# A change to a kernel

A Trainium2 kernel in raw Bass. Each change is traced through the code before it is run; then its result is given, and at the end why.

## The inputs

From the reference program:

~~~python
D_MODEL = 1024
BATCH = 1
SEQ = 512
DEPTH = 1
CHUNK = 64
EPS = 1e-6
SSM_WIDTH = 512
SSM_GROUP = 16
SSM_GROUPS = SSM_WIDTH // SSM_GROUP
SSM_STATE = 64
DT_MIN = 1e-3
DT_MAX = 1e-1
ATT_HEADS = 8
HEAD_DIM = 128
ATT_WIDTH = ATT_HEADS * HEAD_DIM
Q_BLOCK = 128
N_BRANCHES = 2
IN_SPLITS = (
    SSM_WIDTH,
    SSM_WIDTH + ATT_WIDTH,
    SSM_WIDTH + 2 * ATT_WIDTH,
    SSM_WIDTH + 3 * ATT_WIDTH,
    SSM_WIDTH + 3 * ATT_WIDTH + ATT_HEADS,
    SSM_WIDTH + 3 * ATT_WIDTH + ATT_HEADS + D_MODEL,
)
IN_COLS = SSM_WIDTH + 3 * ATT_WIDTH + ATT_HEADS + N_BRANCHES * D_MODEL
PEER_HEADS = 8
PEER_KEYS = 128
PEER_EXPERTS = PEER_KEYS * PEER_KEYS
PEER_QUERY = 256
PEER_HALF = PEER_QUERY // 2
PEER_TOPK = 16
TOKEN_BLOCK = 128
DEPTH_2 = 2
ROPE_THETA = 10000.0
NORM_EPS = 1e-6
A_HEADS = 8
A_NOPE = 64
A_ROPE = 32
A_KV_RANK = 128
A_V_DIM = 64
A_SCALE = (A_NOPE + A_ROPE) ** -0.5
IDX_HEADS = 8
IDX_DIM = 64
TOPK_MAX = 256
B_HEADS = 4
B_QK_DIM = 64
C_HEADS = 16
def setup_inputs(seed=0):
    out = dict(first_inputs(seed))
    for name, value in second_inputs(seed + 1).items():
        if name != "x":
            out[name + "_2"] = value
    return out
def setup_inputs(seed=0):
    import zlib
    import numpy as np
    out = dict(_drawn_inputs(seed))
    spreads = {}
    factors = {'mix_norm_g': 4.815,
     'ssm_a_re': 64.0,
     'ssm_a_im': 3.64,
     'ssm_log_step': 3.778,
     'ssm_b_re': 4.8,
     'ssm_b_im': 4.864,
     'ssm_c_re': 4.852,
     'ssm_c_im': 4.911,
     'q_norm_g': 8.0,
     'k_norm_g': 8.0,
     'ffn_norm_g': 6.378,
     'norm_mix_2': 4.899,
     'norm_ffn_2': 5.333,
     'norm_final_2': 8.112,
     'ev_kv_gain_2': 8.0,
     'ev_lambda_2': 4.304,
     'ev_subln_2': 22.32,
     'od_cmp_pe_2': 12.622}
    for name, (base, spread) in spreads.items():
        noise = np.random.default_rng([zlib.crc32(name.encode()), seed]).standard_normal(out[name].shape)
        drawn = base * np.exp(spread * noise) if base else spread * noise
        out[name] = __import__('jax').numpy.asarray(drawn.astype(out[name].dtype))
    for name, factor in factors.items():
        out[name] = (out[name] * factor).astype(out[name].dtype)
    return out
~~~

## The kernel

This version passes the check below. Parts that the changes do not touch are left out, as marked.

~~~python
import math
from collections import namedtuple
from contextlib import ExitStack, nullcontext
import numpy as np
import concourse.bass as bass
from concourse import mybir
F32 = mybir.dt.float32
BF16 = mybir.dt.bfloat16
F32R = mybir.dt.float32r
U32 = mybir.dt.uint32
ALU = mybir.AluOpType
ACT = mybir.ActivationFunctionType
AX = mybir.AxisListType
P = 128
T = 512
TT = T // P
D = 1024
KD = D // P
# ... lines 19 to 21 left out
SSM_W, SSM_H, SSM_G, SSM_S = 512, 16, 32, 64
PAIRS = SSM_G // 2
SSM_T = SSM_W // P
FOX_H = 8
PEER_H, PEER_K, TOPK = 8, 128, 16
SLOTS = PEER_H * TOPK
DSA_H, DSA_SEL = 8, T // 4
DIFF_H = 4
# ... lines 30 to 33 left out
D_FF = 2816
KF = D_FF // P
LINE, FIRST_FREE = 512, 16512
# ... lines 37 to 39 left out
    def __init__(self, sem):
        self.sem = sem
        self.n = 0
# ... lines 43 to 50 left out
    def __init__(self, eng, tally, turn=None, per=0, tick=None):
        self.eng, self.tally, self.turn, self.per, self.tick = eng, tally, turn, per, tick
        self.base = tally.n
        self.k = 0
# ... lines 55 to 76 left out
def rounded(ap):
    return ap.bitcast(F32R)
def high_half(nc, high, whole):
    return nc.scalar.activation(rounded(high), whole, ACT.Copy)
def low_half(eng, low, whole, high):
    return eng.tensor_tensor(rounded(low), whole, high, ALU.subtract)
def spin(c, bank, n):
    for _ in range(n):
        c.nc.tensor.matmul(c.ps[:, bank, :], c.mask_ident[:, :], c.mask_causal[:, :].unsqueeze(1).to_broadcast([P, TT, P]), start=True, stop=True)
def product(nc, out, w_high, w_low, x_high, x_low, start, stop, **more):
    nc.tensor.matmul(out, rounded(w_high), rounded(x_low), start=start, stop=False, **more)
    nc.tensor.matmul(out, rounded(w_high), rounded(x_high), start=False, stop=False, **more)
    return nc.tensor.matmul(out, rounded(w_low), rounded(x_high), start=False, stop=stop, **more)
class Core:
    def __init__(self, nc, ctx, ins):
        self.nc, self.ctx, self.ins = nc, ctx, ins
        self.names, self.used = 0, FIRST_FREE
        self.gains, self.rstd_rows, self.eps = (self.sbuf(ctx, n, [P, wide]) for n, wide in (("next_gains", KD), ("rstd_rows", TT), ("eps", 1)))
        self.xT = self.sbuf(ctx, "xT", [P, KD, T], at_line=True)
        self.w_ring = self.sbuf(ctx, "w_ring", [P, W_SLOTS, W_SLOT])
        self.h = Halves(self.sbuf(ctx, "h_high", [P, KD, T]), self.sbuf(ctx, "h_low", [P, KD, T]))
        self.sum_squares, self.rstd = self.sbuf(ctx, "sum_squares", [P, T]), self.sbuf(ctx, "rstd", [P, T])
# ... lines 99 to 103 left out
        self.ps = ctx.enter_context(nc.psum_tensor("ps", [P, 8, T], F32))
        self.w_halves = Halves(self.sbuf(ctx, "w_high", [P, 2, W_SLOT]), self.sbuf(ctx, "w_low", [P, 2, W_SLOT]))
        self.more_halves = None
        self.early_high, self.early_low = Tally(self.sem("early_high")), Tally(self.sem("early_low"))
        self.gains_in = Tally(self.sem("gains_in"))
        self.rows_in = [Tally(self.sem(f"rows_in{b}")) for b in range(2)]
        self.w_in = [Tally(self.sem(f"w_in{b}")) for b in range(W_SLOTS)]
        self.dve_step = Tally(self.sem("dve_step"))
        self.dve_tick, self.pool_tick, self.sp_tick, self.act_tick = self.sem("dve_tick"), self.sem("pool_tick"), self.sem("sp_tick"), self.sem("act_tick")
    def sbuf(self, ctx, name, shape, dt=F32, at_line=False):
# ... lines 114 to 120 left out
    def halves(self, ctx, name, shape):
        return Halves(ctx.sbuf(f"{name}_high", shape, at_line=True), ctx.sbuf(f"{name}_low", shape, at_line=True))
    def sem(self, name):
        self.names += 1
        return self.nc.alloc_semaphore(f"{name}_{self.names}")
    def stage(self):
        return Stage(self)
class Stage:
    def __init__(self, core):
        self.core, self.used = core, core.used
        self.memory = ExitStack()
        self.sems = []
# ... lines 133 to 139 left out
        self.core.used = self.used
    def sbuf(self, name, shape, dt=F32, at_line=False):
        return self.core.sbuf(self.memory, name, shape, dt, at_line)
    def sem(self, name):
        self.sems.append(self.core.sem(name))
        return self.sems[-1]
class Norm:
    def __init__(self, c, ctx, gain, dest, rstd=None, squares=None):
        self.c, self.gain, self.dest = c, gain, dest
        self.gains = ctx.sbuf("gains", [P, KD])
        self.rstd = ctx.sbuf("rstd", [P, T]) if rstd is None else rstd
        self.halves = isinstance(dest, Halves)
        self.squared_x = ctx.sbuf("squares", [P, KD, T]) if squares is None else squares
        self.whole = self.squared_x if self.halves else dest
        self.gain_in, self.squared, self.summed, self.inverted, self.rooted, self.normed, self.high, self.low = (
            ctx.sem(n) for n in ("gain_in", "squared", "summed", "inverted", "rooted", "normed", "x_high", "x_low"))
    def load(self, sp):
        sp.dma_start(self.gains[:, :], self.gain.rearrange("(k p) -> p k", p=P), allow_slow_non_contiguous=True).then_inc(self.gain_in, 16)
# ... lines 158 to 160 left out
    def sum(self, pe):
# ... lines 162 to 167 left out
    def root(self, act):
        act.wait_ge(self.summed, 1)
        self.c.nc.scalar.activation(self.rstd[:, :], self.c.ps[:, 7, :], ACT.Sqrt, bias=self.c.eps[:, 0:1], scale=1.0 / D).then_inc(self.rooted, 1)
    def split(self, act):
        if self.halves:
            for k in range(KD):
                act.wait_ge(self.normed, k + 1)
                high_half(self.c.nc, self.dest.high[:, k, :], self.whole[:, k, :]).then_inc(self.high, 1)
    def apply(self, dve):
        v = self.c.nc.vector
        dve.wait_ge(self.rooted, 1)
        v.reciprocal(self.rstd[:, :], self.rstd[:, :]).then_inc(self.inverted, 1)
        dve.wait_ge(self.gain_in, 16)
        dve.wait_ge(self.inverted, 1)
        def rest(k):
            dve.wait_ge(self.high, k + 1)
            low_half(v, self.dest.low[:, k, :], self.whole[:, k, :], self.dest.high[:, k, :]).then_inc(self.low, 1)
        for k in range(KD):
            v.scalar_tensor_tensor(self.whole[:, k, :], self.c.xT[:, k, :], self.gains[:, k:k + 1], self.rstd[:, :], ALU.mult, ALU.mult).then_inc(self.normed, 1)
            if self.halves and k >= 1:
                rest(k - 1)
        if self.halves:
            rest(KD - 1)
        dve.wait_ge(self.normed, KD)
# ... lines 192 to 201 stand in the diff
        sp.dma_start(self.c.gains[:, :], self.gain.rearrange("(k p) -> p k", p=P), allow_slow_non_contiguous=True).then_inc(self.gains_in, 16)
    def clear(self, dve):
        dve.sem_inc(self.summed, self.ring)
        self.c.nc.vector.memset(self.c.sum_squares[:, :], 0.0).then_inc(self.cleared, 1)
        dve.wait_ge(self.cleared, 1)
    def of_tile(self, i, b):
        n = i * self.tiles + b
        return n, (slice(None), bass.ds(n, 1) if not isinstance(n, int) else slice(n, n + 1))
    def act_tile(self, act, i, b):
# ... lines 211 to 214 left out
        if self.split:
            c.nc.scalar.activation(rounded(tile_of(c.h.high, i, self.tiles, b)), x, ACT.Identity, scale=c.gains[column]).then_inc(self.high, 1)
        hold(act, self.summed, n + 1, c.act_tick)
        c.nc.scalar.activation(self.squares[:, b % self.ring, :], x, ACT.Square).then_inc(self.squared, 1)
        if not self.split:
            hold(act, self.squared, n + 1, c.act_tick)
            c.nc.scalar.activation(tile_of(self.plain, i, self.tiles, b), x, ACT.Identity, scale=c.gains[column]).then_inc(self.high, 1)
# ... lines 222 to 238 left out
class Late:
    def __init__(self, c, ctx, wide=True, rows=False):
        self.c, self.wide, self.rows = c, wide, rows
        self.summed, self.rooted, self.inverted = (ctx.sem(n) for n in ("rstd_summed", "rstd_rooted", "rstd_inverted"))
        self.n = wide + rows
    def sum(self, pe):
# ... lines 245 to 251 left out
    def root(self, act):
# ... lines 253 to 258 left out
    def invert(self, dve):
# ... lines 260 to 269 left out
class Weights:
    def __init__(self, turns, per_turn, source, kt=KD, parts=1, can_split=2):
        self.turns, self.per_turn, self.source, self.parts = turns, per_turn, source, parts
        self.kt = [kt] * per_turn if isinstance(kt, int) else kt
        self.pieces = [len(source(0, b)) for b in range(per_turn)]
        self.base = None
        self.split, self.split_at, self.can_split = 0, 0, min(per_turn, can_split)
    def first_in(self, c, b):
        return c.w_in[b].sem, self.base[b] + 16 * self.pieces[b]
    def half_slots(self, b):
        return (b,)
    def halves(self, c, b):
        of, at = (c.w_halves, b) if b < 2 else (c.more_halves, b - 2)
        return [buf[:, at, 0:self.kt[b] * P] for buf in of]
    def flat(self, c, b):
        return [*self.halves(c, b), c.w_ring[:, b, 0:self.kt[b] * P]]
    def slot(self, buf, b):
        return buf[:, b, 0:self.kt[b] * P].rearrange("p (k n) -> p k n", n=P)
    def load(self, c, sp, i, b):
        for place, view in self.source(i, b):
            sp.dma_start(self.slot(c.w_ring, b)[place], view).then_inc(c.w_in[b].sem, 16)
    def ring_slots(self, b):
        return (b,)
# ... lines 293 to 299 left out
class SplitAhead:
    def __init__(self, c, ahead, n, pieces=1):
        self.c, self.w, self.pieces = c, ahead, pieces
        tiles = 0 if ahead is None else min(n, ahead.can_split)
        self.n = tiles * pieces
        self.base = c.early_high.n
        self.made = 0
# ... lines 307 to 315 left out
    def piece(self, n):
        flat = self.w.flat(self.c, n // self.pieces)
        wide, at = flat[0].shape[-1] // self.pieces, n % self.pieces
        return [buf[:, at * wide:(at + 1) * wide] for buf in flat]
    def high(self, act):
        high, _, whole = self.piece(self.made)
        act.wait_ge(*self.w.first_in(self.c, self.made // self.pieces))
        high_half(self.c.nc, high, whole).then_inc(self.c.early_high.sem, 1)
        self.made += 1
    def low(self, eng, of):
        for n in range(self.n):
            eng.wait_ge(self.c.early_high.sem, self.base + n + 1)
            high, low, whole = self.piece(n)
            low_half(of, low, whole, high).then_inc(self.c.early_low.sem, 1)
Programs = namedtuple("Programs", "sync gpsimd tensor scalar vector slots_free tile_free")
# ... lines 331 to 370 left out
                one.vector(dve)
def projection(c, ctx, w, evacuate, rhs=None, ahead=None, whole=None, before={}, after={}, norm=None, between={}, unrolled=(), alternate=False,
               behind=None, wait_x=None, first_bank=0, own_halves=False, behind_tile={}, tail=None, ahead_by_dve=False, followed=False):
    nc = c.nc
    rhs = c.h if rhs is None else rhs
    rhs = rhs if isinstance(rhs, list) else [rhs] * w.per_turn
# ... lines 377 to 383 stand in the diff
        ahead.count(c)
    lag = 1 if per_turn > 2 else 0
    split_ahead = SplitAhead(c, ahead, per_turn - lag, 2 if ahead_by_dve else 1)
    def ready(i, b):
        return i * per_turn + (per_turn + b + 1)
    def freed(i, b):
        return i * per_turn + (b + 1)
    def turn_loop(eng, body, first=0, last=turns):
# ... lines 392 to 398 left out
        at = 0
# ... lines 400 to 430 left out
    def gpsimd(pool):
        if "pool" in before:
            before["pool"](pool)
        def body(i, first=0):
            for b in range(first, per_turn):
                pool.wait_ge(high, i * per_turn + (b + 1))
                high_of, low_of, raw = w.flat(c, b)
# ... lines 438 to 447 left out
    def tensor(pe):
# ... lines 449 to 455 left out
        def body(i):
            for b in range(per_turn):
                part, bank = b % parts, first_bank + b // parts + (per_turn // parts * (i % 2) if alternate else 0)
# ... lines 459 to 461 left out
                w_high, w_low = (buf.rearrange("p (k n) -> p k n", n=P) for buf in w.halves(c, b))
# ... lines 463 to 579 left out
    def slots_free(act):
        act.wait_ge(mm_done, freed(turns, per_turn - 1))
# ... lines 582 to 584 left out
ALL = (slice(None), slice(None), slice(None))
def columns(w, turns, per_turn, col0=0):
    view = w.rearrange("(k p) n -> p k n", p=P)
    def source(i, b):
        at = i * (per_turn * P) + (col0 + b * P)
        return [(ALL, view[:, :, bass.ds(at, P)])]
    return Weights(turns, per_turn, source, view.shape[1])
def tile_of(buf, i, per_turn, b):
    return buf[:, i * per_turn + b, :]
def project_copy(c, w, dest, ahead=None, before={}, after={}, norm=None, between={}, **more):
    nc = c.nc
    def act(eng, i, wait_tile, bank_free, split):
        for b in range(w.per_turn):
            wait_tile(b)
            nc.scalar.activation(tile_of(dest, i, w.per_turn, b), c.ps[:, b, :], ACT.Copy).then_inc(bank_free, 1)
            split(b)
    project(c, w, {"act": act}, ahead=ahead, before=before, after=after, norm=norm, between=between, **more)
def project_scaled(c, w, dest, ahead=None, before={}, behind_tile={}):
    nc = c.nc
    assert w.turns == 1
    def act(eng, i, wait_tile, bank_free, split):
        for b in range(w.per_turn):
            split(b)
    def dve(eng, i, wait_tile, bank_free):
        for b in range(w.per_turn):
# ... lines 610 to 622 stand in the diff
                d = tile_of(dest, i, tiles, b)
                nc.vector.tensor_tensor(d, d, c.ps[:, first_bank + b + (tiles * (i % 2) if alternate else 0), :], ALU.add).then_inc(bank_free, w.parts)
                if feed is not None:
                    feed.dve_tile(eng, i, b)
        def act(eng, i, wait_tile, bank_free, split):
            for b in range(tiles):
                for part in range(w.parts):
                    split(b * w.parts + part)
                hold(eng, bank_free, i * w.per_turn + (w.per_turn + (b + 1) * w.parts), c.act_tick)
                feed.act_tile(eng, i, b)
        if feed is None:
            how = dict(evacuate={"dve": dve}, before=before)
        else:
            how = dict(evacuate={"act": act, "dve": dve}, before={**before, "sp": feed.load, "dve": feed.clear}, after={"dve": feed.end})
        if whole is not None:
            how["before"] = {**how["before"], "pe": lambda pe: spin(c, 6, 6)}
        if first is None or next_gain is not None:
            how["tail"] = (6, 16)
        how.update(rhs=rhs, ahead=ahead, whole=whole, unrolled=unrolled if alternate or first is None else "all", alternate=alternate)
        if first is None:
# ... lines 643 to 685 stand in the diff
def rotation(c, ctx, w, tables, scales, dest, ahead=None, before={}, after={}, beside=None, unturned=None, dims=None, inside={}, **more):
    nc = c.nc
    per_turn = w.per_turn
    moved = None if dims is None else ctx.sbuf("moved", [P, per_turn, T])
    copied, swapped, scaled = ctx.sem("copied"), ctx.sem("swapped"), ctx.sem("scaled")
    table = tables if callable(tables) else lambda i, b: tables[b]
    turned = lambda i, b: unturned is None or i * per_turn + b < unturned
    by_pe = lambda i, b: dims is not None and dims[i * per_turn + b] != 64
    swaps_before = lambda i, b: sum(by_pe(0, x) for x in range(i * per_turn + b)) if dims is not None else 0
    quarters = [(slice(32 * q, 32 * q + 32), slice(32 * (q ^ 1), 32 * (q ^ 1) + 32)) for q in range(4)]
    def act(eng, i, wait_tile, bank_free, split):
        for b in range(per_turn):
            wait_tile(b)
            if turned(i, b):
                if by_pe(i, b):
                    nc.scalar.activation(moved[:, b, :], c.ps[:, b, :], ACT.Copy).then_inc(copied, 1)
# ... lines 702 to 715 left out
    def dve(eng, i, wait_tile, bank_free):
        for b in range(per_turn):
# ... lines 718 to 721 left out
            scale = scales(i, b) if callable(scales) else scales[b]
# ... lines 723 to 726 left out
            part = c.ps[:, 4 + b, :]
# ... lines 728 to 734 left out
ROWS_N = 256
class RowWeights:
    per_turn = 2
    def __init__(self, w, outputs, buffers=None, first=ROWS_N):
        self.split, self.split_at, self.can_split = 0, 0, 1
        self.view = w.rearrange("(k p) n -> p k n", p=P)
        pieces = []
        for col, n, name, func in outputs:
# ... lines 743 to 751 left out
        for col, n, dest, func in pieces:
# ... lines 753 to 758 left out
        self.used = [len(x) for x in self.chunks]
        if self.columns(-1) < ROWS_N:
            self.chunks[-1].append((self.columns(-1), 0, ROWS_N - self.columns(-1), None, None))
        self.base = self.copied = self.begun = None
    def columns(self, j):
        return sum(n for _, _, n, _, _ in self.chunks[j])
    def ring_slots(self, b):
        return (2 * b, 2 * b + 1)
    def slot(self, buf, j):
        return buf[:, j % 2, 0:KD * self.columns(j)].rearrange("p (k n) -> p k n", k=KD)
    def half_slots(self, j):
        assert j == 0
        return (0, 1)
    def halves(self, c, j):
        at = 0 if j == 0 else (j - 1) % 2 * (2 * W_SLOT)
        return [buf[:, :, :].rearrange("p s n -> p (s n)")[:, at:at + KD * self.columns(j)] for buf in (c.more_halves if j else c.w_halves)]
    def flat(self, c, j):
        return [*self.halves(c, j), self.whole(c)[:, j % 2, 0:KD * self.columns(j)]]
    def first_in(self, c, j):
        return c.rows_in[j % 2].sem, self.loaded(j)
    def whole(self, c):
        return c.w_ring[:, :, :].rearrange("p (s two) n -> p s (two n)", two=2)
    def load(self, c, sp, i, b):
        j = 2 * i + b
        if j < len(self.chunks):
            for at, col, n, _, _ in self.chunks[j]:
                sp.dma_start(self.slot(self.whole(c), j)[:, :, at:at + n], self.view[:, :, col:col + n]).then_inc(c.rows_in[b].sem, 16)
    def loaded(self, j):
        return self.base[j % 2] + 16 * sum(len(self.chunks[x]) for x in range(j % 2, j + 1, 2))
# ... lines 788 to 790 left out
        self.base = [c.rows_in[b].n for b in range(2)]
# ... lines 792 to 794 left out
def project_rows(c, w, beside={}, ahead=None, late=None, added=None):
    nc = c.nc
    n_chunks = len(w.chunks)
    parts = TT * sum(n - 1 for n in w.used)
# ... lines 799 to 801 left out
    ctx = c.stage()
    high, low, mm_done, copied, part_copied = (ctx.sem(n) for n in ("rows_high", "rows_low", "rows_done", "rows_copied", "rows_part_copied"))
    w.copied = copied
    c.more_halves = c.halves(ctx, "w_rows", [P, 4, W_SLOT])
    w_high, w_low = ([w.halves(c, j)[x] for j in range(n_chunks)] for x in range(2))
    whole = lambda j: w.flat(c, j)[2]
    by_k = lambda flat: flat.rearrange("p (k n) -> p k n", k=KD)
    split_ahead = SplitAhead(c, ahead, 2)
    with nc.Block() as block:
# ... lines 811 to 859 left out
        def _(act):
# ... lines 861 to 881 left out
            for j in range(n_chunks):
                for t in range(TT):
                    act.wait_ge(mm_done, TT * j + t + 1)
                    for x, (at, _, n, (name, to), func) in enumerate(w.chunks[j][:w.used[j]]):
                        dest, found = w.buffers[name][:, t, to:to + n], c.ps[:, t, at:at + n]
# ... lines 887 to 890 left out
                        copy.then_inc(copied if x == w.used[j] - 1 else part_copied, 1)
# ... lines 892 to 897 left out
            if parts > 0:
                act.wait_ge(part_copied, parts)
        @block.vector
        def _(dve):
            if added is not None:
                added.dve(dve)
            if late is not None:
                late.invert(dve)
            if "dve" in beside:
# ... lines 907 to 926 stand in the diff
        rows = ctx.sbuf("rows", [P, TT, D])
        late = Late(c, ctx, wide=False, rows=True)
        transposed, copied, stored = ctx.sem("transposed"), [ctx.sem(f"copied{h}") for h in range(2)], ctx.sem("stored")
        out_rows = out[0].rearrange("(t p) d -> p t d", p=P)
        bank = lambda t, h: (2 * t + h) % 6
        with nc.Block() as block:
            @block.tensor
            def _(pe):
                late.sum(pe)
# ... lines 936 to 943 left out
            def _(act):
                late.root(act)
                late.wait(act)
                for t in range(TT):
                    act.wait_ge(transposed, 2 * t + 1)
                    nc.scalar.activation(rows[:, t, 0:T], c.ps[:, bank(t, 0), :], ACT.Identity, scale=c.rstd_rows[:, t:t + 1]).then_inc(copied[0], 1)
# ... lines 950 to 963 left out
def attention(c, turns, units, scale, staging, sinks, lag=3, whole=None):
# ... lines 965 to 974 left out
    with c.stage() as ctx:
# ... lines 976 to 982 left out
        scaled = ctx.sem("scaled")
# ... lines 984 to 1176 left out
        def wait_moved(eng, last, engine=None):
# ... lines 1178 to 1294 left out
                        v.tensor_tensor(inverse[:, n, :], inverse[:, n, :], pair["gate"](t), ALU.mult).then_inc(inverted, 1)
# ... lines 1296 to 1324 left out
    tiles, ring, low_at = buf.shape[1], 4, 32
    with c.stage() as ctx:
        squares = ctx.sbuf("squares", [P, ring, T])
        chosen = ctx.sbuf("chosen", [P, 2 * tiles - 1])
        spread = ctx.sbuf("spread", [low_at + tiles, tiles])
        rstd = c.rstd[0:tiles, :]
        parts = ctx.sbuf("parts", [low_at + tiles, T])
        zeroed, set_up, squared, summed, rooted, inverted, high, split, widened, normed = (
            ctx.sem(n) for n in ("zeroed", "set_up", "squared", "summed", "rooted", "inverted", "high", "split", "widened", "normed"))
# ... lines 1334 to 1405 left out
        gains = ctx.sbuf("gains", [P, 2 * FOX_H])
        pair = ctx.sbuf("pair", [P, 2])
# ... lines 1408 to 1433 left out
        self.z, self.e, self.low = (ctx.sbuf(n, [P, TT, FOX_H]) for n in ("z", "e", "low"))
        self.zed, self.exped, self.logged, self.ready, self.summed, self.copied, self.cum_low, self.moved = (
            ctx.sem(n) for n in ("zed", "exped", "logged", "ready", "summed", "copied", "cum_low", "moved"))
# ... lines 1437 to 1447 left out
        self.c.nc.scalar.activation(e, e, ACT.Exp, scale=-1.0).then_inc(self.exped, 1)
# ... lines 1449 to 1460 left out
    def high_half(self, act):
        act.wait_ge(self.summed, 1)
        high_half(self.c.nc, self.cum.high[:, :], self.c.ps[0:FOX_H, 4, :]).then_inc(self.copied, 1)
    def low_half(self, dve):
        dve.wait_ge(self.copied, 1)
        low_half(self.c.nc.vector, self.cum.low[:, :], self.c.ps[0:FOX_H, 4, :], self.cum.high[:, :]).then_inc(self.cum_low, 1)
# ... lines 1467 to 1473 left out
SPANS = T // PH
# ... lines 1475 to 1485 left out
        self.S = [ctx.sbuf(n, [P, PAIRS, SPANS]) for n in ("s_re", "s_im")]
        self.kernel = ctx.sbuf("kernel", [P, SSM_H, SSM_G])
        self.product = ctx.sbuf("product", [P, PAIRS, P])
# ... lines 1489 to 1501 left out
        self.c, self.gain, self.rows, self.scaled = c, gain, rows, scaled
        self.gains = ctx.sbuf("gains", [P, KD])
        self.total = ctx.sbuf("total", [P, TT])
        self.squares = squares
        self.x_in = [ctx.sem(f"x_in{t}") for t in range(TT)]
        self.gain_in, self.squared, self.rooted, self.inverted, self.scaled_act, self.scaled_dve, self.turned, self.high, self.low = (
            ctx.sem(n) for n in ("gain_in", "squared", "rooted", "inverted", "scaled_act", "scaled_dve", "turned", "x_high", "x_low"))
# ... lines 1509 to 1511 left out
    def load(self, sp):
        sp.dma_start(self.gains[:, :], self.gain.rearrange("(k p) -> p k", p=P), allow_slow_non_contiguous=True).then_inc(self.gain_in, 16)
# ... lines 1514 to 1524 left out
    def root(self, act):
        pass
# ... lines 1527 to 1538 left out
    def split(self, act):
        act.wait_ge(self.gain_in, 16)
        for k in range(KD):
            act.wait_ge(self.turned, k + 1)
            self.c.nc.scalar.activation(rounded(self.c.h.high[:, k, :]), self.c.ps[:, 4 + k % 4, :], ACT.Copy, scale=self.gains[:, k:k + 1]).then_inc(self.high, 1)
# ... lines 1544 to 1971 left out
TD = DENSE * P
# ... lines 1973 to 1976 left out
RING = 4
V_RAW = 4
TURN = 16
EARLY_AT = (2, 5, 7, 10, 13, 15)
# ... lines 1981 to 1988 left out
    def __init__(self, uT):
        self.uT, self.base, self.split, self.split_at, self.can_split = uT, None, 0, 0, 2
    def ring_slots(self, b):
        return (b,)
    def half_slots(self, b):
        return (b,)
    def flat(self, c, b):
        return [*(buf[:, b, :] for buf in c.w_halves), c.w_ring[:, b, :]]
    def first_in(self, c, b):
        return c.w_in[b].sem, self.base[b] + 16
    def load(self, c, sp, i, b):
        sp.dma_start(c.w_ring[:, b, :], self.uT[early_chunk(b), :, :]).then_inc(c.w_in[b].sem, 16)
# ... lines 2001 to 2048 left out
    def wait_tile(self, pe, k):
        pe.wait_ge(self.low, k + 1)
# ... lines 2051 to 2065 left out
        def add(k):
            dve.wait_ge(self.turned, k + 1)
            v.tensor_tensor(c.xT[:, k, :], c.xT[:, k, :], c.ps[:, self.banks[k], :], ALU.add).then_inc(self.added, 1)
# ... lines 2069 to 2086 left out
    def root(self, act):
        c = self.c
        act.wait_ge(self.summed, 1)
        c.nc.scalar.activation(c.rstd_rows[:, :], c.ps[:, 6, 0:TT], ACT.Sqrt, bias=c.eps[:, 0:1], scale=1.0 / D).then_inc(self.rooted, 1)
    def invert(self, dve):
        dve.wait_ge(self.rooted, 1)
        self.c.nc.vector.reciprocal(self.c.rstd_rows[:, :], self.c.rstd_rows[:, :]).then_inc(self.inverted, 1)
# ... lines 2094 to 2183 left out
CAND_AT = [sum(CAND_ROWS[:i]) for i in range(TOPK)]
# ... lines 2185 to 2316 left out
                def load(m):
                    if U_RING <= m < EARLY + AHEAD_U:
                        sp.wait_ge(u_low, m - U_RING + 1)
                        sp.dma_start(u_raw[:, m % U_RING, :], w_early.uT[early_chunk(m) if m < EARLY else m - EARLY, :, :]).then_inc(c.w_in[m % U_RING].sem, 16)
                def keep(m):
                    sp.wait_ge(gelued, m + 1)
                    sp.dma_start(route.early_all[m], hidden[:, m % OUT_RING, :]).then_inc(hidden_out[m % OUT_RING], 16)
# ... lines 2324 to 2525 left out
def peer_experts(c, uT, uv, route, h_row, ring, room, opening, next_gain, ahead):
    nc = c.nc
    PER = TURN
# ... lines 2529 to 2781 left out
    def __init__(self, c, ctx, dims):
        self.c, self.dims = c, dims
        self.of = {dim: (ctx.sbuf("cos", [P, T]), ctx.sbuf("sin", [P, T]), *([ctx.sbuf("swap", [P, P])] if dim != 64 else [])) for dim in dims}
        self.tables_in, self.scaled = ctx.sem("tables_in"), ctx.sem("tables_scaled")
    def load(self, sp):
        for dim in self.dims:
            for table, name in zip(self.of[dim], ("cos", "sin", "swap")):
                sp.dma_start(table[:, :], self.c.ins[f"c_{name}{dim}"]).then_inc(self.tables_in, 16)
# ... lines 2790 to 2799 left out
LAM_INIT = 0.8 - 0.6
# ... lines 2801 to 2879 left out
    def load(self, sp):
        sp.dma_start(self.lam[:, :, :], self.given.partition_broadcast(P)).then_inc(self.lam_in, 16)
# ... lines 2882 to 2891 left out
    def act(self, act):
        act.wait_ge(self.dotted, 1)
        self.c.nc.scalar.activation(self.dots[:, :], self.dots[:, :], ACT.Exp).then_inc(self.exped, 1)
# ... lines 2895 to 2901 left out
    def load(self, sp):
        sp.dma_start(self.w_uk[:, :, :], self.given[0].rearrange("(j two) d c -> (two d) j c", two=2)).then_inc(self.up_in, 16)
        sp.dma_start(self.w_uv[:, :, :], self.given[1].rearrange("h c d -> c h d")).then_inc(self.up_in, 16)
# ... lines 2905 to 3070 left out
def odd_weights(A):
    w_in, w_out = A["od_w_in"][0], A["od_w_out"][0]
    view = w_in.rearrange("(k p) n -> p k n", p=P)
    KEYS = [OD[name] + b * P for name in ("kc", "ks", "kw", "vc") for b in range(2)]
# ... lines 3075 to 3347 left out
def kernel(**inputs):
# ... lines 3349 to 3358 left out
    ins = {name: nc.dram_tensor(f"in_{name}_dram", a.shape, mybir.dt.from_np(a.dtype), kind="ExternalInput").ap() for name, a in arrays.items()}
# ... lines 3360 to 3363 left out
~~~

## The check

Each version is built for the chip and then run in the instruction-level simulator with its race detector on. The run must end, and the outputs must be finite and agree with the reference within bounds. A version can fail by a data race, a semaphore race, a deadlock, NaN or inf, wrong values, a read of memory that it has not written, or a refusal by the build. The simulator fills memory that was never written with NaN and refuses most reads of bytes that still belong to an earlier tile.

## Change 1, to the kernel above

~~~diff
--- before.py
+++ after.py
@@ -192,10 +192,10 @@
     def wait(self, pe, k):
         pe.wait_ge(self.low, k + 1)
 class Feed:
-    def __init__(self, c, ctx, gain, tiles, plain=None):
+    def __init__(self, c, ctx, gain, tiles, plain=None, squares=None):
         self.c, self.gain, self.tiles, self.split, self.plain = c, gain, tiles, plain is None, plain
         self.ring = min(2, tiles)
-        self.squares = ctx.sbuf("squares", [P, self.ring, T])
+        self.squares = ctx.sbuf("squares", [P, self.ring, T]) if squares is None else squares
         self.gains_in, self.cleared, self.squared, self.high, self.low, self.summed = (
             ctx.sem(n) for n in ("next_gains_in", "cleared", "squared", "x_high", "x_low", "summed"))
     def load(self, sp):
@@ -377,7 +377,7 @@
     turns, per_turn, parts = w.turns, w.per_turn, w.parts
     mm_done, bank_free, high, low = (ctx.sem(n) for n in ("mm_done", "bank_free", "high", "low"))
     x_high, x_low = ctx.sem("x_high"), ctx.sem("x_low")
-    if per_turn > 2 and (behind is None or own_halves):
+    if per_turn > 2 and (behind is None or own_halves) and not isinstance(w, DownWeights):
         c.more_halves = c.halves(ctx, "w", [P, per_turn - 2, max(w.kt) * P])
     fresh = w.count(c)
     if ahead is not None:
@@ -610,13 +610,13 @@
             wait_tile(b)
             nc.vector.tensor_tensor(dest[:, b, :], c.ps[:, b, :], c.rstd[:, :], ALU.mult).then_inc(bank_free, 1)
     project(c, w, {"act": act, "dve": dve}, ahead=ahead, before=before, behind_tile=behind_tile, tail=(0, 8))
-def project_add(c, w, dest, rhs, whole=None, ahead=None, before={}, next_gain=None, plain=None, first=None, ctx=None, ready=None, first_bank=0):
+def project_add(c, w, dest, rhs, whole=None, ahead=None, before={}, next_gain=None, plain=None, first=None, ctx=None, ready=None, first_bank=0, squares=None):
     nc = c.nc
     tiles = w.per_turn // w.parts
     alternate = tiles == 1
     unrolled = ("dve",) if alternate else ()
     with c.stage() if ctx is None else nullcontext(ctx) as ctx:
-        feed = None if next_gain is None else Feed(c, ctx, next_gain, tiles, plain)
+        feed = None if next_gain is None else Feed(c, ctx, next_gain, tiles, plain, squares)
         def dve(eng, i, wait_tile, bank_free):
             for b in range(tiles):
                 wait_tile(b)
@@ -643,43 +643,304 @@
             project(c, w, ctx=ctx, **how)
         else:
             project_in_turn(c, first, projection(c, ctx, w, behind=first, wait_x=ready, first_bank=first_bank, **how))
-def project_swiglu(c, ctx, w, dest, ahead):
+class GateUpWeights:
+    per_turn = 4
+    def __init__(self, w_gate, w_up):
+        self.views = [w.rearrange("(k p) n -> p k n", p=P) for w in (w_gate, w_up)]
+        self.base, self.split, self.split_at, self.can_split = None, 0, 0, 2
+    def ring_slots(self, b):
+        return (b,)
+    def half_slots(self, b):
+        return (b,)
+    def flat(self, c, b):
+        return [*(buf[:, b, :] for buf in c.w_halves), c.w_ring[:, b, :]]
+    def first_in(self, c, b):
+        return self.loaded(c, b // 2, b % 2)
+    def loaded(self, c, i, up):
+        b = 2 * (i % 2) + up
+        return c.w_in[b].sem, self.base[b] + 16 * (i // 2 + 1)
+    def load_tile(self, c, sp, i, up):
+        b = 2 * (i % 2) + up
+        sp.dma_start(c.w_ring[:, b, :].rearrange("p (k n) -> p k n", n=P), self.views[up][:, :, i * P:(i + 1) * P]).then_inc(c.w_in[b].sem, 16)
+    def load(self, c, sp, i, b):
+        self.load_tile(c, sp, b // 2, b % 2)
+    def count(self, c):
+        self.base = [c.w_in[b].n for b in range(self.per_turn)]
+        for b in range(self.per_turn):
+            c.w_in[b].n += 16 * (KF // 2)
+        return True
+class DownWeights(Weights):
+    combos = None
+    def halves(self, c, b):
+        return [buf[:, b, 0:self.kt[b] * P] for buf in self.combos]
+def project_swiglu(c, ctx, w, dest, ahead, raw_x):
     nc = c.nc
-    gate = ctx.sbuf("gate", [P, 2, T])
+    HK, HT, FIRST, N = KD // 2, T // 2, 2, 7
+    SLOT = HK * P
+    SLOTS_W = 4
+    gate, up = ctx.sbuf("gate", [P, 2, T]), ctx.sbuf("up", [P, T])
+    s3 = ctx.sbuf("s3", [P, 1, SLOT])
+    combos = c.halves(ctx, "combos", [P, 3, KD * P])
+    ahead.combos = combos
     late = Late(c, ctx)
+    gained, combined, t_high, t_low = (ctx.sem(n) for n in ("gained", "combined", "t_high", "t_low"))
+    tile_high, tile_low, tile_done, high, low, s_made, product_done = (
+        ctx.sem(n) for n in ("tile_high", "tile_low", "tile_done", "high", "low", "s_made", "product_done"))
+    p1_read, p5_read, u2_read, u3_read, gate_added, up_added = (
+        ctx.sem(n) for n in ("p1_read", "p5_read", "u2_read", "u3_read", "gate_added", "up_added"))
     scaled, gated, rescaled, made, dest_high, dest_low = (ctx.sem(n) for n in ("scaled", "gated", "rescaled", "made", "dest_high", "dest_low"))
-    def act(eng, i, wait_tile, bank_free, split):
-        for j in range(2):
-            eng.wait_ge(scaled, i * 2 + (j + 1))
-            nc.scalar.activation(gate[:, j, :], gate[:, j, :], ACT.Silu).then_inc(gated, 1)
-            split(2 * j)
-            eng.wait_ge(made, i * 2 + (j + 1))
-            high_half(nc, tile_of(dest.high, i, 2, j), gate[:, j, :]).then_inc(dest_high, 1)
-            split(2 * j + 1)
-    def dve(eng, i, wait_tile, bank_free):
+    early, late_t = slice(0, HT), slice(HT, T)
+    first_k, last_k = slice(0, HK), slice(HK, KD)
+    t1, t3, t2, t4 = raw_x[:, first_k, early], raw_x[:, first_k, late_t], raw_x[:, last_k, late_t], raw_x[:, last_k, early]
+    T4_AT, T1_AT, T2_AT = 0, 1, 2
+    bank = lambda i, name: 4 * (i % 2) + "xyzv".index(name)
+    tile_bank = lambda b: 4 * (b // 2) + b % 2
+    half_bank = lambda i, name: c.ps[:, bank(i, name), 0:HT]
+    split_ahead = SplitAhead(c, ahead, 2)
+    def combo(at):
+        return [buf[:, at, :].rearrange("p (k t) -> p k t", t=HT) for buf in combos]
+    of_x = [[buf[:, first_k, early] for buf in c.h], [buf[:, last_k, early] for buf in c.h], combo(T4_AT), combo(T1_AT), combo(T2_AT),
+            [buf[:, last_k, late_t] for buf in c.h], [buf[:, first_k, late_t] for buf in c.h]]
+    def ring(n):
+        at = n % SLOTS_W * SLOT
+        return [buf[:, :, :].rearrange("p b n -> p (b n)")[:, at:at + SLOT] for buf in c.w_halves]
+    def quarter(i, row, col):
+        return c.w_ring[:, 2 * (i % 2) + row, col * SLOT:(col + 1) * SLOT]
+    def of_w(i, n):
+        return (quarter(i, 0, 0), quarter(i, 0, 1), quarter(i, 1, 1), quarter(i, 1, 0), quarter(i, 0, 0), quarter(i, 0, 1), s3[:, 0, :])[n]
+    def nth(i, n):
+        return (i - FIRST) * N + n
+    def sync(sp):
+        for i in range(FIRST, 2 * FIRST):
+            for row in range(2):
+                if i == FIRST:
+                    sp.wait_ge(c.early_low.sem, w.split_at)
+                else:
+                    sp.wait_ge(tile_low, 2 + row + 1)
+                w.load_tile(c, sp, i, row)
+        sp.wait_ge(gained, KD)
+        for i in range(2 * FIRST, KF):
+            for row in (1, 0):
+                sp.wait_ge(low, nth(i - 2, 3 if row else 5) + 1)
+                w.load_tile(c, sp, i, row)
+        for b in range(ahead.per_turn):
+            sp.wait_ge(low, nth(KF - 2 + b // 2, 3 if b % 2 else 5) + 1)
+            ahead.load(c, sp, 0, b)
+    def gpsimd(pool):
+        pool.wait_ge(c.early_low.sem, w.split_at)
+        pool.sem_inc(tile_low, 2)
+        for b in (2, 3):
+            pool.wait_ge(tile_high, b - 1)
+            high_of, low_of, raw = w.flat(c, b - 2)
+            low_half(nc.gpsimd, low_of, c.w_ring[:, b, :], high_of).then_inc(tile_low, 1)
+        for i in range(FIRST, KF):
+            for n in range(N):
+                pool.wait_ge(high, nth(i, n) + 1)
+                high_of, low_of = ring(nth(i, n))
+                low_half(nc.gpsimd, low_of, of_w(i, n), high_of).then_inc(low, 1)
+        split_ahead.low(pool, nc.gpsimd)
+    def tensor(pe):
+        for b in range(2 * FIRST):
+            pe.wait_ge(tile_low, b + 1)
+            w_high, w_low = (buf[:, b % 2, :] for buf in c.w_halves)
+            for k in range(KD):
+                rows_k = slice(k * P, (k + 1) * P)
+                mm = product(nc, c.ps[:, tile_bank(b), :], w_high[:, rows_k], w_low[:, rows_k], c.h.high[:, k, :], c.h.low[:, k, :],
+                             start=(k == 0), stop=(k == KD - 1))
+            mm.then_inc(tile_done, 1)
+            if b == 0:
+                late.sum(pe)
+        for i in range(FIRST, KF):
+            for n in range(N):
+                pe.wait_ge(low, nth(i, n) + 1)
+                if n == 0:
+                    if i < 2 * FIRST:
+                        pe.wait_ge(made, i - 1)
+                    else:
+                        pe.wait_ge(up_added, 2 * (i - 1 - FIRST))
+                if i == FIRST and n in (2, 6):
+                    pe.wait_ge(t_low, 3 if n == 2 else 4)
+                if n == 4:
+                    pe.wait_ge(p1_read, i - FIRST + 1)
+                if n == 5:
+                    pe.wait_ge(p5_read, i - FIRST + 1)
+                if n == 6:
+                    pe.wait_ge(u2_read, i - FIRST + 1)
+                w_high, w_low = ring(nth(i, n))
+                x_high, x_low = of_x[n]
+                for k in range(HK):
+                    rows_k = slice(k * P, (k + 1) * P)
+                    mm = product(nc, half_bank(i, "xyvzxzx"[n]), w_high[:, rows_k], w_low[:, rows_k], x_high[:, k, :], x_low[:, k, :],
+                                 start=(k == 0 and n < 4), stop=(k == HK - 1), skip_group_check=True)
+                mm.then_inc(product_done, 1)
+        pe.wait_ge(up_added, 2 * (KF - 1 - FIRST))
+    def scalar(act):
+        def split_tile(b):
+            act.wait_ge(*w.loaded(c, b // 2, b % 2))
+            act.wait_ge(tile_done, b - 1)
+            high_of, _, _ = w.flat(c, b - 2)
+            high_half(nc, high_of, c.w_ring[:, b, :]).then_inc(tile_high, 1)
+        def split(i, n):
+            if i == KF:
+                return
+            g = nth(i, n)
+            if g < SLOTS_W:
+                act.wait_ge(tile_done, 3 + g // 2)
+            else:
+                act.wait_ge(product_done, g - SLOTS_W + 1)
+            if n < 3:
+                act.wait_ge(*w.loaded(c, i, n // 2))
+            else:
+                act.wait_ge(s_made, 4 * (i - FIRST) + (2, 3, 4, 1)[n - 3])
+            high_of, _ = ring(g)
+            high_half(nc, high_of, of_w(i, n)).then_inc(high, 1)
+        def split_combo(to, of):
+            nc.scalar.activation(rounded(to), of, ACT.Copy).then_inc(t_high, 1)
+        def swish(i):
+            act.wait_ge(scaled, i + 1)
+            nc.scalar.activation(gate[:, i % 2, :], gate[:, i % 2, :], ACT.Silu).then_inc(gated, 1)
+        def finish(i):
+            act.wait_ge(made, i + 1)
+            high_half(nc, dest.high[:, i, :], gate[:, i % 2, :]).then_inc(dest_high, 1)
+        def keep(i, n, sem, to, name):
+            act.wait_ge(product_done, nth(i, n) + 1)
+            nc.scalar.activation(to, half_bank(i, name), ACT.Copy).then_inc(sem, 1)
+        for k in range(KD):
+            nc.scalar.activation(raw_x[:, k, :], c.xT[:, k, :], ACT.Identity, scale=c.gains[:, k:k + 1]).then_inc(gained, 1)
+        late.root(act)
+        split_tile(2)
+        for at, of, n in ((T1_AT, t1, 1), (T2_AT, t2, 3), (T4_AT, t4, 4)):
+            act.wait_ge(combined, n)
+            split_combo(combo(at)[0], of)
+        swish(0)
+        split_tile(3)
+        finish(0)
+        split(FIRST, 0)
+        split(FIRST, 1)
+        swish(1)
+        split(FIRST, 2)
+        split(FIRST, 3)
+        act.wait_ge(tile_done, 4)
+        split_combo(of_x[6][0], t3)
+        for i in range(FIRST, KF):
+            act.wait_ge(dest_low, i - 1)
+            keep(i, 0, p1_read, gate[:, i % 2, early], "x")
+            split(i, 4)
+            finish(i - 1)
+            split(i, 5)
+            split(i, 6)
+            act.wait_ge(made, i)
+            keep(i, 3, p5_read, up[:, late_t], "z")
+            split(i + 1, 0)
+            keep(i, 4, u2_read, gate[:, i % 2, late_t], "x")
+            split(i + 1, 1)
+            if i == KF - 1:
+                for n in (2, 3):
+                    act.wait_ge(product_done, nth(i, n) + 1)
+                    split_ahead.high(act)
+            split(i + 1, 2)
+            swish(i)
+            keep(i, 6, u3_read, up[:, early], "x")
+            split(i + 1, 3)
+        finish(KF - 1)
+    def vector(dve):
         v = nc.vector
-        for j in range(2):
-            wait_tile(2 * j)
-            eng.wait_ge(dest_low, i * 2 + (j + 1))
-            v.tensor_tensor(gate[:, j, :], c.rstd[:, :], c.ps[:, 2 * j, :], ALU.mult).then_inc(scaled, 1)
-            eng.wait_ge(gated, i * 2 + (j + 1))
-            eng.sem_inc(bank_free, 1)
-            v.tensor_tensor(gate[:, j, :], gate[:, j, :], c.rstd[:, :], ALU.mult).then_inc(rescaled, 1)
-            wait_tile(2 * j + 1)
-            eng.wait_ge(rescaled, i * 2 + (j + 1))
-            v.tensor_tensor(gate[:, j, :], gate[:, j, :], c.ps[:, 2 * j + 1, :], ALU.mult).then_inc(made, 1)
-            eng.wait_ge(made, i * 2 + (j + 1))
-            eng.sem_inc(bank_free, 1)
-            eng.wait_ge(dest_high, i * 2 + (j + 1))
-            low_half(v, tile_of(dest.low, i, 2, j), gate[:, j, :], tile_of(dest.high, i, 2, j)).then_inc(dest_low, 1)
-    def invert(dve):
-        dve.sem_inc(dest_low, 2)
+        def less(to, a, b, n):
+            if n > 1:
+                dve.wait_ge(combined, n - 1)
+            v.tensor_tensor(to, a, b, ALU.subtract).then_inc(combined, 1)
+        def low_combo(to, of, n):
+            dve.wait_ge(t_high, n)
+            low_half(v, to[1], of, to[0]).then_inc(t_low, 1)
+        def sums(i, which):
+            if i == KF:
+                return
+            a11, a12, a21, a22 = (quarter(i, row, col) for row in range(2) for col in range(2))
+            done = 4 * (i - FIRST)
+            if which == 3:
+                dve.wait_ge(*w.loaded(c, i, 0))
+                dve.wait_ge(*w.loaded(c, i, 1))
+                if i > FIRST:
+                    dve.wait_ge(low, nth(i - 1, 6) + 1)
+                v.tensor_tensor(s3[:, 0, :], a11, a21, ALU.subtract).then_inc(s_made, 1)
+            elif which == 1:
+                dve.wait_ge(s_made, done + 1)
+                v.tensor_tensor(a21, a21, a22, ALU.add).then_inc(s_made, 1)
+            elif which == 2:
+                dve.wait_ge(low, nth(i, 0) + 1)
+                dve.wait_ge(s_made, done + 2)
+                v.tensor_tensor(a11, a21, a11, ALU.subtract).then_inc(s_made, 1)
+            else:
+                dve.wait_ge(low, nth(i, 1) + 1)
+                dve.wait_ge(s_made, done + 3)
+                v.tensor_tensor(a12, a12, a11, ALU.subtract).then_inc(s_made, 1)
+        def rescale(i):
+            dve.wait_ge(gated, i + 1)
+            v.tensor_tensor(gate[:, i % 2, :], gate[:, i % 2, :], c.rstd[:, :], ALU.mult).then_inc(rescaled, 1)
+        def finish(i):
+            dve.wait_ge(dest_high, i + 1)
+            low_half(v, dest.low[:, i, :], gate[:, i % 2, :], dest.high[:, i, :]).then_inc(dest_low, 1)
+        def scale_tile(i):
+            dve.wait_ge(tile_done, 2 * i + 1)
+            v.tensor_tensor(gate[:, i, :], c.rstd[:, :], c.ps[:, tile_bank(2 * i), :], ALU.mult).then_inc(scaled, 1)
+        def make_tile(i):
+            rescale(i)
+            dve.wait_ge(tile_done, 2 * i + 2)
+            dve.wait_ge(rescaled, i + 1)
+            v.tensor_tensor(gate[:, i, :], gate[:, i, :], c.ps[:, tile_bank(2 * i + 1), :], ALU.mult).then_inc(made, 1)
+            finish(i)
+        def scale(i):
+            dve.wait_ge(gate_added, 2 * (i - FIRST) + 2)
+            v.tensor_tensor(gate[:, i % 2, :], gate[:, i % 2, :], c.rstd[:, :], ALU.mult).then_inc(scaled, 1)
+        def make(i):
+            rescale(i)
+            dve.wait_ge(up_added, 2 * (i - FIRST) + 2)
+            dve.wait_ge(rescaled, i + 1)
+            v.tensor_tensor(gate[:, i % 2, :], gate[:, i % 2, :], up[:, :], ALU.mult).then_inc(made, 1)
+            finish(i)
+        def add(i, to, name, sem):
+            v.tensor_tensor(to, to, half_bank(i, name), ALU.add).then_inc(sem, 1)
+        dve.wait_ge(gained, HK)
+        less(t1, t3, t1, 1)
+        dve.wait_ge(gained, KD)
+        less(t3, t2, t3, 2)
+        less(t2, t2, t1, 3)
+        less(t4, t4, t2, 4)
         late.invert(dve)
         late.wait(dve)
+        for n, (at, of) in enumerate(((T1_AT, t1), (T2_AT, t2), (T4_AT, t4))):
+            low_combo([rounded_of for rounded_of in combo(at)], of, n + 1)
+        scale_tile(0)
+        sums(FIRST, 3)
+        sums(FIRST, 1)
+        make_tile(0)
+        scale_tile(1)
+        sums(FIRST, 2)
+        sums(FIRST, 4)
+        make_tile(1)
+        low_combo(of_x[6], t3, 4)
+        for i in range(FIRST, KF):
+            dve.wait_ge(p1_read, i - FIRST + 1)
+            dve.wait_ge(product_done, nth(i, 1) + 1)
+            add(i, gate[:, i % 2, early], "y", gate_added)
+            sums(i + 1, 3)
+            sums(i + 1, 1)
+            sums(i + 1, 2)
+            dve.wait_ge(u2_read, i - FIRST + 1)
+            dve.wait_ge(product_done, nth(i, 5) + 1)
+            add(i, gate[:, i % 2, late_t], "z", gate_added)
+            scale(i)
+            sums(i + 1, 4)
+            dve.wait_ge(u3_read, i - FIRST + 1)
+            add(i, up[:, early], "v", up_added)
+            dve.wait_ge(p5_read, i - FIRST + 1)
+            add(i, up[:, late_t], "x", up_added)
+            make(i)
+    def slots_free(act):
+        act.wait_ge(product_done, nth(KF - 1, N - 1) + 1)
     def ready(pe, b, x):
-        pe.wait_ge(dest_low, 2 + x + 1)
-    return projection(c, ctx, w, {"act": act, "dve": dve}, ahead=ahead, before={"act": late.root, "dve": invert}, between={1: {}}, behind_tile={(0, 0): late.sum},
-                      after={"dve": lambda eng: eng.wait_ge(dest_low, 2 * w.turns + 2)}), ready
+        pe.wait_ge(dest_low, x + 1)
+    return Programs(sync, gpsimd, tensor, scalar, vector, slots_free, None), ready, s3
 def project_rope(c, w, tables, scales, dest, ahead=None, before={}, after={}, beside=None, unturned=None):
     with c.stage() as ctx:
         project_in_turn(c, rotation(c, ctx, w, tables, scales, dest, ahead, before, after, beside, unturned))
@@ -907,20 +1168,21 @@
                 beside["dve"](dve)
     ctx.__exit__()
 def ffn_weights(w_gate, w_up, w_down):
-    gate, up, down = (w.rearrange("(k p) n -> p k n", p=P) for w in (w_gate, w_up, w_down))
-    def pair(i, b):
-        return [(ALL, (gate, up)[b % 2][:, :, bass.ds(i * (2 * P) + b // 2 * P, P)])]
+    down = w_down.rearrange("(k p) n -> p k n", p=P)
     parts = [KD, KF // 3, KF // 3]
     def part(i, b):
         at = sum(parts[:b])
         return [(ALL, down[:, at:at + parts[b], bass.ds(i * P, P)])]
-    return Weights(KF // 2, 4, pair), Weights(KD, len(parts), part, parts, parts=len(parts))
+    return GateUpWeights(w_gate, w_up), DownWeights(KD, len(parts), part, parts, parts=len(parts))
 def ffn(c, weights, next_gain, ahead=None, plain=None):
     w_gate_up, w_down = weights
     with c.stage() as ctx:
+        a_at = c.nc.sbuf_base + -c.used % LINE
         a = c.halves(ctx, "a", [P, KF, T])
-        first, ready = project_swiglu(c, ctx, w_gate_up, a, w_down)
-        project_add(c, w_down, c.xT, a, ahead=ahead, next_gain=next_gain, plain=plain, first=first, ctx=ctx, ready=ready, first_bank=4)
+        c.names += 1
+        raw_x = c.nc.alloc_sbuf_tensor_at(f"gained_x_{c.names}", [P, KD, T], F32, offset=a_at + (KF - KD) * T * 4)
+        first, ready, squares = project_swiglu(c, ctx, w_gate_up, a, w_down, raw_x)
+        project_add(c, w_down, c.xT, a, ahead=ahead, next_gain=next_gain, plain=plain, first=first, ctx=ctx, ready=ready, squares=squares)
 def store_normed(c, gained, out):
     nc = c.nc
     with c.stage() as ctx:
~~~

### Trace

1. The hunks, in order:
   - `Feed` takes an optional `squares` buffer.
   - `projection` allocates no `more_halves` for `DownWeights`.
   - `project_add` forwards `squares`.
   - `GateUpWeights` (ring slot `2*(i%2)+row`) and `DownWeights` (halves in `combos`) are new.
   - `project_swiglu` becomes two plain tiles per matrix, then 20 turns of seven half products. It uses all 8 PSUM banks, `gate`, `up`, `s3`, `combos` and about twenty semaphores.
   - `ffn` places `raw_x` over the end of `a.high` and drops `first_bank=4`.

2. Is the algebra right? With A11, A12 the gate's halves, A21, A22 the up matrix's, and B the x quadrants, the `less` calls give T1=B12-B11, T3=B22-B12, T2=B22-T1 and t4=B21-T2=-T4. `sums` gives S3=A11-A21, S1=A21+A22, S2=S1-A11 and S4=A12-S2. Bank x holds P1, then P1+P6, then +P7. Bank y holds P2, bank z holds P5 then +P3, and bank v holds -P4. So gate early = P1+P2, gate late = U2+P5+P3, up early = U3-P4 and up late = U3+P5. These are the four correct blocks.

3. Do the accumulation flags keep x and z? `start=(k == 0 and n < 4)` starts x, y, v and z once each, and n=4,5,6 add. Each name is its own bank, so no start clears another group. The Trainium skill's PSUM page says such a clear covers one bank in the written quadrants.

4. Do engines meet in a bank? n=4 waits `p1_read`, n=5 waits `p5_read`, n=6 waits `u2_read`. DVE reads x only after `u3_read`. Turn i=4 reuses banks 0-3 after `up_added` 2, and turns 2 and 3 wait `made` 1 and 2 for the tile banks. At i=21 the banks are 4-7. The down product now starts at bank 0, and `pe.wait_ge(up_added, 2 * (KF - 1 - FIRST))` is 38, which covers i=20. The banks close.

5. Does the half ring hold? Two slots of 1024 floats form four of 512. g=0,1 wait `tile_done` 3 and g=2,3 wait 4. Later g waits `product_done` g-3, so g=4 waits 1. Pool's low has finished before that product, so the writes are ordered.

6. `raw_x` is 16384 bytes at `a_at + 28672`, which is tiles 14-21 of `a.high` if `a_at` is its start; the allocator body is left out. Its last readers are T3's split and low half, before the loop. `dest.high` tile 14 comes much later. `gained` orders the `less` reads after the ACT writes, and SP's `gained` wait protects `c.gains` from the later Feed load.

7. Deadlock, first trips. ACT's root follows PE tile 0 and `late.sum`. `split_tile(2)` needs `tile_done` 1. The three combos need `combined` 1, 3, 4. `swish(0)` needs `scaled` 1, then `finish(0)` needs `made` 1. `split(2,0)` and `split(2,1)` need `tile_done` 3. DVE then gets low(2,0) and low(2,1). PE at (2,6) needs `t_low` 4, fed by ACT's T3 split after `tile_done` 4.

8. In a middle trip, DVE waits low(i,6) and low(i+1,0), both split by ACT before `swish(i)`. In the last trip `split(22, n)` returns and `split_ahead.high` waits product (21,2), then (21,3). Those are the last readers of combos slots 0 and 1. Slot 2 is last read by (21,4), before `slots_free`. No cycle appears.

9. `gate` reuse: `dest_low` i-1 covers the finish of i-2. `up` reuse waits `made` i. `s3` reuse waits low(i-1,6). As Feed's squares it is [P,1,512] with ring 1, written after a down product, hence after low(21,6). All of these close.

10. Raw ring loads. Loads i=2,3 wait the early low halves and `tile_low` 3 and 4. Later row 0 waits low(i-2,5), and n=5 needs `s_made` 4, so every DVE use of row 0 is over. Row 1 waits only low(i-2,3), and n=3 needs just `s_made` 2. Yet the third sum, `v.tensor_tensor(a11, a21, a11, ALU.subtract)`, still reads a21 in row 1. Is that read ordered before the load?

11. For i≥3 it is. ACT issues `split(i,3)` after `swish(i-1)`, which waits `scaled` from `scale(i-1)`. DVE issues that after `sums(i,2)`, and the Trainium skill's tensor page calls VectorE strict FIFO.

12. For i=2 the order differs. DVE runs `scale_tile(1)`, then `sums(FIRST, 2)`, then `sums(FIRST, 4)`. ACT's `swish(1)` waits `scaled` 2, produced before the third sum. `split(2,2)` and `split(2,3)` then wait `tile_done` 4, the load, and `s_made` 2. `tile_done` 4 comes from PE through `tile_low` 4 and `tile_high` 2, none of it DVE's later work. Pool makes low(2,3) after high(2,3). SP, past `gained`, waits low 4 and loads i=4 row 1 into `w_ring[:, 1, :]`, which holds a21 of i=2. The third sum itself waits only low 1 and `s_made` 2. No wait runs from it to this DMA. By timing the sum likely ends first, since low(2,3) is three Pool operations later, but nothing enforces it.

13. Down's `count` is no longer called in `project_swiglu`. Whether `SplitAhead` or the `fresh` path covers this lies in left-out lines. Persistent buffers plus the stage come to roughly 225 KB from the printed shapes; `W_SLOTS` and some buffers are left out, so the total cannot be formed.

14. Algebra, banks, ring and progress all close. The one printed gap is the first-trip read of a21 by DVE against SP's DMA for i=4 row 1, which a race detector can report although values would likely be right. It is a missing order rather than a certain collision. The forecast is a data race.

Verdict before the run: it fails with a data race (chance of passing: 46 in 100).

### Result

The version failed with a data race.

~~~text
RaceCondition: Single-core race (core 0)
WRITE(w_ring_5) without proper synchronization with prior op READ(w_ring_5) which is DVE instruction #2742, but this WRITE is only synchronized with DVE instructions through #2741. The current op is SDMA packets on HWDGE queue of SP (qSPDynamicHW) engines 0,1,2,3,4,5,6,7,8,9,10,11,12,13,14,15 (#611 on engine 0).
Prior Instruction I-19400 : DVE TensorTensor wait:S[s_made_503]>=2 out=[dt.float32@w_ring_5_set:[[4096, 128], [1, 512]]] in=[dt.float32@w_ring_5_set+1024:[[4096, 128], [1, 512]], dt.float32@w_ring_5_set:[[4096, 128], [1, 512]]] op=AluOpType.subtract  update:S[s_made_503]++1
Current Instruction I-15499 :  SP DMACopy wait:S[low_502]>=4 out=[dt.float32@w_ring_5_set+1024:[[4096, 128], [128, 8], [1, 128]]] in=[dt.float32@in_ffn_w_up_dram_set+512:[[2816, 128], [360448, 8], [1, 128]]] queue=qSPDynamicHW mode=Copy oob_is_err=True cce_op=AluOpType.bypass single_packet=False ant_dge_precooked=True  update:S[w_in1_23]+=16
~~~

## Trying a fix

Step 12 found it: the READ, DVE #2742, waits `s_made` 2 and takes a21 from `w_ring` offset 1024; SP's load waits only `low` 4. Row 1 loads need turn i-2's third `s_made` increment. Waiting in `sync` orders exactly this DMA and leaves the DVE sequence alone.

~~~diff
--- before.py
+++ after.py
@@ -723,4 +723,6 @@
             for row in (1, 0):
                 sp.wait_ge(low, nth(i - 2, 3 if row else 5) + 1)
+                if row:
+                    sp.wait_ge(s_made, 4 * (i - 2 - FIRST) + 3)
                 w.load_tile(c, sp, i, row)
         for b in range(ahead.per_turn):
~~~

For i=4 the new wait is `s_made` 3, raised by the sum that reads a21. That sum needs only low(2,0) and `s_made` 2, so no cycle forms. Later `s_made` increments follow the counted ones on DVE. Row 0 already follows `s_made` 4, and down's row 1 load follows `scale(19)`. The main risk is a hidden second fault, in the left-out `fresh` path or the space total; a pass is likelier than not. Chance of passing: 77 in 100.

The patched version failed with a data race.

~~~text
RaceCondition: Single-core race (core 0)
WRITE(w_ring_5) without proper synchronization with prior op READ(w_ring_5) which is Activation instruction #1671, but this WRITE is only synchronized with Activation instructions through #1667. The current op is SDMA packets on HWDGE queue of SP (qSPDynamicHW) engines 0,1,2,3,4,5,6,7,8,9,10,11,12,13,14,15 (#650 on engine 0).
Prior Instruction I-19295 : ACT Activation wait:S[w_in0_22]>=912 out=[dt.float32r@combos_high_489_set:[[3072, 128], [1, 1024]]] in=[dt.float32@w_ring_5_set:[[4096, 128], [1, 1024]], 0, 1, 0] func=ActivationFunctionType.Copy  update:S[early_high_17]++1
[cut]
~~~

### A second try, on top of the first

The first fault is gone: the order it lacked now holds, and a fault it hid shows. The printed READ is `split_ahead.high` for down tile 0, ACT #1671, after (21,4)'s `keep`. SP's WRITE knows ACT only through #1667. Counting back over `keep` (21,4), `keep` (21,3) and `split(21, 6)`, #1667 is `split(21, 5)`, which is what the load of down's b=2 waits for. From #611, i=4 row 1, the rest of gate and up reach #646 and down's three loads #647 to #649, so #650 is one more load. Change 1 dropped the old path's `ahead.count(c)`, so `fresh = w.count(c)` is likely true and down likely loads its first tiles again, unguarded. The message is cut, so the WRITE's own wait is unseen. Down must be counted before its `SplitAhead`, as `projection` does.

~~~diff
--- before.py
+++ after.py
@@ -697,4 +697,5 @@
     tile_bank = lambda b: 4 * (b // 2) + b % 2
     half_bank = lambda i, name: c.ps[:, bank(i, name), 0:HT]
+    ahead.count(c)
     split_ahead = SplitAhead(c, ahead, 2)
     def combo(at):
~~~

Counting down here restores the order that `projection` uses, so its later `w.count(c)` should report that the tiles are already on their way and SP should load each first tile once. The gate and up counts were already added, so the bases should stay the same. The risk is that the left-out `count` or `fresh` lines behave otherwise, or that down's turns with `combos` or `s3` hide another missing order. A pass is likelier than not. Chance of passing: 79 in 100.

The patched version passed the check.

The pass confirms the two patches together; the patched version was not run on a chip, and no run tested `ahead.count(c)` alone. With them both races are gone; the second patch adds no wait, and likely works by removing a second load. What `count` and `fresh` do was guessed at left-out lines. That down must be counted before its `SplitAhead` is not shown: the printed `SplitAhead` lines take their base from `c.early_high.n`. The guess behind the patch needs the call only before down's own `w.count(c)`. "orders exactly this DMA" is wrong: `if row:` covers every row 1 load from i=4 to 21, and from i=5 on `scaled` already ordered them.

## Why change 1 failed

The first rule comes from the first message: a write into a ring slot needs order after the last read of the bytes it replaces. Step 12 traced the pair. Before change 1 no printed line of `project_swiglu` combined weights in place, so no printed line there made DVE a reader of the ring.

The second rule is the same for ScalarE: down's raw tile must stay until the early split has read it. `project_swiglu` already loads down's first tiles, so they must be counted for that load; by the guess above, this has to come before down's own `w.count(c)`. The old body went through `projection`, whose printed `ahead.count(c)` did that. Change 1 returns `Programs` directly and lost the call. That the missing count makes down's own program load the tiles again is likely, since it rests on left-out lines; the pass agrees with it.

A chip is exposed too. The Trainium skill's overview calls unsynced concurrent access to one memory a real hazard, and its SBUF page gives DMA and engines separate ports. New weights could reach a21 before the subtract reads it. This concerns the first fault. Wrong values from the second are not shown.

The trace in hindsight. Step 12 decided the first run, and step 11 rightly confined that gap to i=2. Step 13 touched the second fault: it noted that down's `count` is no longer called, and left the effect open. Step 14 then called the read of a21 the one printed gap, while the dropped call was printed as well.

Recounts that agree: 28672 bytes and tiles 14-21 in step 6, the 38 in step 4, and about 225 KB in step 13 with `FIRST_FREE` included.

The pass of the patched version answers step 13's doubt about space for the build, and raises no objection to step 6's `a_at`. Step 12's guess that the sum likely ends first in time stays not run.

To carry over. When a DMA refills a slot whose parts another engine combines in place, list every reader of the slot, including sums that write elsewhere, and check that the refill is ordered after the last read on each engine. Do this separately for the prologue trip, where the loop's incidental ordering may be missing. When new code replaces a helper, list the bookkeeping calls that the helper made and carry over each that is still needed.
